# A change to a kernel

A Trainium2 kernel in raw Bass. Each change is traced through the code before it is run; then its result is given, and at the end why.

## The inputs

From the reference program:

~~~python
D_MODEL = 1024
BATCH = 1
SEQ = 256
DEPTH = 2
N_A_LAYERS = DEPTH // 2
N_B_LAYERS = DEPTH - N_A_LAYERS
D_FF = ((8 * D_MODEL // 3) + 127) // 128 * 128
CONV_WIDTH = 31
HEAD_DIM = 128
N_HEADS = D_MODEL // HEAD_DIM
MOBA_BLOCK = 256
MOBA_TOPK = 3
Q_CHUNK = 32
RMS_EPS = 1e-6
LN_EPS = 1e-5
MACARON_WEIGHT = 0.5
NEG_INF = -1e30
GRID_W = 64
NORM_EPS = 1e-6
NA_HEADS = 8
NA_HEAD_DIM = 64
NA_WIDTH = NA_HEADS * NA_HEAD_DIM
NA_KH_MAX = 8
NA_KW = 16
SSD_D_INNER = D_MODEL
SSD_HEAD_DIM = 64
SSD_HEADS = SSD_D_INNER // SSD_HEAD_DIM
SSD_GROUPS = 4
SSD_STATE = 128
SSD_CONV = 4
SSD_CHUNK = 128
SSD_CONV_DIM = SSD_D_INNER + 2 * SSD_GROUPS * SSD_STATE
DT_MIN = 0.001
DT_MAX = 0.1
EVEN_SPLITS = [NA_WIDTH, 2 * NA_WIDTH, 3 * NA_WIDTH,
               3 * NA_WIDTH + SSD_D_INNER,
               3 * NA_WIDTH + SSD_D_INNER + SSD_CONV_DIM]
EVEN_IN_WIDTH = 3 * NA_WIDTH + SSD_D_INNER + SSD_CONV_DIM + 2 * SSD_HEADS
EVEN_MIX_WIDTH = NA_WIDTH + SSD_D_INNER
def setup_inputs(seed=0):
    out = dict(first_inputs(seed))
    for name, value in second_inputs(seed + 1).items():
        if name != "x":
            out[name + "_2"] = value
    return out
def setup_inputs(seed=0):
    import zlib
    import numpy as np
    out = dict(_drawn_inputs(seed))
    spreads = {}
    factors = {'ffn_norm_post': 3.133,
     'kv_norm': 3.862,
     'even_mix_norm_2': 4.556,
     'na_q_norm_2': 8.0,
     'na_k_norm_2': 8.0,
     'na_rel_bias_2': 8.0,
     'ssd_conv_b_2': 8.0,
     'ssd_D_2': 200.0,
     'ssd_out_norm_2': 6.736,
     'odd_mix_norm_2': 8.0,
     'gqa_q_norm_2': 8.0,
     'gqa_k_norm_2': 8.0,
     'ffn_norm_2': 5.234}
    for name, (base, spread) in spreads.items():
        noise = np.random.default_rng([zlib.crc32(name.encode()), seed]).standard_normal(out[name].shape)
        drawn = base * np.exp(spread * noise) if base else spread * noise
        out[name] = __import__('jax').numpy.asarray(drawn.astype(out[name].dtype))
    for name, factor in factors.items():
        out[name] = (out[name] * factor).astype(out[name].dtype)
    return out
~~~

## The kernel

This version passes the check below. Parts that the changes do not touch are left out, as marked.

~~~python
from contextlib import ExitStack
import numpy as np
import concourse.bass as bass
from concourse import mybir
F32 = mybir.dt.float32
F32R = mybir.dt.float32r
ACT = mybir.ActivationFunctionType
ALU = mybir.AluOpType
AX = mybir.AxisListType
D = 1024
FF = 2816
NJ = FF // 256
# ... lines 13 to 17 left out
WINDOW = 160
NF = WINDOW // 2
BIG = 1.0e33
NEG = -1.0e30
GAINS = (["pre00", "post00", "mixpre0", "mixpost0", "pre01", "post01", "pre10", "post10",
# ... lines 23 to 35 left out
DFT = {"main": 0, "tail": WINDOW, "taps": 2 * WINDOW, "back": 3 * WINDOW}
N_DFT = 3 * WINDOW + 256
def fourier():
    w = 2 * np.pi * (np.arange(NF) + 0.5) / WINDOW
# ... lines 40 to 47 left out
    c[0:NF, DFT["back"]:] = np.concatenate([np.cos(a), -np.sin(a)], axis=1) * 2 / WINDOW
# ... lines 49 to 124 left out
def pack_rows(i):
    a, b = i["ffn_norm_pre"], i["ffn_norm_post"]
    v = {"pre00": a[0, 0], "post00": b[0, 0], "pre01": a[0, 1], "post01": b[0, 1],
         "pre10": a[1, 0], "post10": b[1, 0], "pre11": a[1, 1], "post11": b[1, 1],
         "mixpre0": i["mix_norm_pre"][0], "mixpre1": i["mix_norm_pre"][1],
# ... lines 130 to 142 left out
    wdt = i["even_w_in_2"][0][:, 4608:4640].reshape(8, 128, 32).transpose(1, 0, 2).reshape(128, 256)
    return np.concatenate([tiles(i["ssd_conv_w_2"][0], 16),
                           tiles(i["ssd_conv_b_2"], 16), wdt,
                           tiles(i["conv_ln_g"], 8), tiles(i["conv_ln_b"], 8)], axis=1)
def pack_bias(i):
    return np.concatenate([i["conv_b_in"][0].reshape(2, 4, 256).transpose(1, 0, 2).ravel(), i["conv_b_out"][0],
                           i["conv_b_dw"][0]])[None]
STAGES = ("a", "conv", "b", "c", "attn", "d", "even", "e", "odd", "f")
PIECES = {"a": 33, "conv": 12, "b": 33, "c": 33, "attn": 16, "d": 33, "even": 24, "e": 33, "odd": 10, "f": 33}
FIRST = {s: sum(PIECES[q] for q in STAGES[:n]) for n, s in enumerate(STAGES)}
N_PIECES = sum(PIECES.values())
ENTRY = {"a": "pre00", "conv": "mixpre0", "b": "pre01", "c": "pre10", "attn": "kv", "d": "pre11", "even": "evenmix",
         "e": "ffn0", "odd": "oddmix", "f": "ffn1"}
AFTER = {s: ENTRY[q] for s, q in zip(STAGES, STAGES[1:])}
POST = {"a": "post00", "conv": "mixpost0", "b": "post01", "c": "post10", "attn": "mixpost1", "d": "post11"}
HALF = ("a", "b", "c", "d")
LATE = {ENTRY[s] for s in "abcdef"}
def ffn_cols(f, j):
    return FIRST[f] + (3 * j - 1 if j else 0)
def ffn_rows(f, j):
    return FIRST[f] + (3 * j + 4 if j < NJ - 1 else 32)
def pair_bank(j, t):
# ... lines 165 to 170 stand in the diff
    def __init__(self, sem):
        self.sem, self.n, self.at = sem, 0, {}
    def __call__(self, *step, by=1):
        self.n += by
        assert self.at.setdefault(step, self.n) == self.n, step
        return self.sem, by
class Silent:
    def __getattr__(self, name):
        return self
    def __call__(self, *a, **k):
        return self
class Waits:
    def __init__(self, engine):
        self.engine, self.seen = engine, {}
    def wait_ge(self, steps, *step):
        if isinstance(self.engine, Silent):
            return
        n = steps.at[step]
        if self.seen.get(steps, 0) < n:
            self.engine.wait_ge(steps.sem, n)
            self.seen[steps] = n
class Room:
    pass
def spread(ap, at, n):
    dims = [list(d) for d in ap.ap]
    return bass.AP(tensor=ap.tensor, offset=ap.offset, ap=dims[:at] + [[0, n]] + dims[at:])
def build(nc, x_in, w_in, rows_in, small_in, cols_in, bias_in, taps_in, rpb_in, cst_in, out):
    ctx = ExitStack()
    with ctx:
# ... lines 200 to 206 left out
        def bank(b, n=1):
            return ps[:, 512 * b:512 * (b + n)]
# ... lines 209 to 249 left out
        with ExitStack() as early:
            cv = Room()
            cv.bhl = sb("bhl", [128, 4096], F32R, early)
            cv.W = sb("spectra", [NF, 3, D], F32, early)
# ... lines 254 to 262 left out
            with ExitStack() as ph:
# ... lines 264 to 266 left out
                cv.y = sb("cy", [NF, 2, 2, 256], F32, ph)
                cv.y2 = sb("cy2", [NF, 2, 2, 256], F32, ph)
                cv.yh = sb("cyh", [NF, 2, 2, 256], F32R, ph)
                cv.yl = sb("cyl", [NF, 2, 2, 256], F32R, ph)
# ... lines 271 to 344 left out
        squared, act_hi, silu, hT_hi = steps("squared"), steps("act_hi"), steps("silu"), steps("hT_hi")
        kept, exped, copied = steps("kept"), steps("exped"), steps("copied")
        act_lo, hT_lo, scaled, added, product = steps("act_lo"), steps("hT_lo"), steps("scaled"), steps("added"), steps("product")
# ... lines 348 to 408 left out
            def fill(self, most, done):
                while most and self.room(done):
                    self.need(self.next + 1)
                    most -= 1
# ... lines 413 to 416 left out
        def tensor_program(pe, on):
# ... lines 418 to 432 left out
            def project(name, p, t, b, emptied_by, act=(xTh, xTl), bias=None, mid=None):
                on.wait_ge(act_lo, name, t, 1)
                clear(b)
                emptied[b] = [emptied_by]
                if bias is not None:
                    mm(bank(b), ones2[:, :], bias, True, False)
                for half in range(2):
                    if p + half < HALVED:
                        on.wait_ge(lo, p + half, "half")
                    else:
                        on.wait_ge(*split_of(p + half))
                    H, L = hi_part(p + half, 4), lo_part(p + half, 4)
                    for k in range(4):
                        kk = 4 * half + k
                        if k == 2 and p + half < HALVED:
                            on.wait_ge(lo, p + half)
                        m = mm3(bank(b), act[0][:, kk, t, :], act[1][:, kk, t, :], H[:, k, :], L[:, k, :],
                                kk == 0 and bias is None, kk == 7)
                    if t == 1:
                        m.then_inc(*multiplied(p + half))
                    elif half == 1:
                        m.then_inc(*projected(p))
                    if half == 0 and mid:
                        mid()
            def project_t(name, p, act, b0, emptied_by, mid=None):
                on.wait_ge(act_lo, name, 0, 1)
                on.wait_ge(act_lo, name, 1, 1)
# ... lines 460 to 479 left out
            def down(stage, p, t, lhs, first, last, emptied_by, mid=None):
                on.wait_ge(*split_of(p))
                if first:
                    clear(2 * t, 2 * t + 1)
                H, L = hi_part(p, 2), lo_part(p, 2)
                for k in range(2):
                    if k and mid:
                        mid()
                    for half in range(2):
                        u = slice(512 * half, 512 * half + 512)
                        m = mm3(bank(2 * t + half), lhs(k)[0], lhs(k)[1], H[:, k, u], L[:, k, u],
                                first and k == 0, last and k == 1)
# ... lines 492 to 497 left out
            def turn_in(name, t):
                on.wait_ge(ident_in)
                on.wait_ge(scaled, name, t)
                for b in range(2):
                    clear(6 + b)
                    transposes(6 + b, [xn[:, t, 512 * b + 128 * k:512 * b + 128 * k + 128] for k in range(4)]).then_inc(*flipped(name, t, b))
                    emptied[6 + b] = [(act_lo, name, t, b)]
            def post_step(stage, t):
                return (product, "post", stage, t) if stage in POST else (added, stage, t)
            def ffn(f, beside=None):
                r, name = rooms[f], ENTRY[f]
                def gate(j, t, mid=None):
                    project(name, ffn_cols(f, j), t, ffn_bank(j, t), (product, f, j, t), mid=mid)
                def turn(j, ts):
                    b = turn_bank(j, ts[0])
                    clear(b)
                    for t in ts:
                        on.wait_ge(product, f, j, t)
# ... lines 516 to 532 left out
                for j in range(2, NJ - 1):
# ... lines 534 to 538 left out
                    if beside:
                        beside(j)
                j = NJ - 1
                for t in range(2):
                    gate(j, t)
                    dn(j - 1, t, lambda: turn(j, (t,)))
                    if t == 1 and f in AFTER:
                        turn_in(AFTER[f], 0)
                    dn(j, t)
            def spectrum(j):
                n = j - 4
                if 0 <= n < 4:
                    part, u = spectrum_of(n)
                    b = 7 - j % 2
                    clear(b)
                    on.wait_ge(made, "dft")
                    on.wait_ge(made, "taps")
                    h, l = (table(p, "taps", NF, NF * part) for p in (cv.dfh, cv.dfl))
                    mm3(bank(b)[0:NF, :], h, l, cv.th[:, u], cv.tl[:, u], True, True).then_inc(*formed("taps", n))
                    emptied[b] = [(copied, "spectra", n)]
            def conv():
                p0 = FIRST["conv"]
                on.wait_ge(made, "ones2")
# ... lines 562 to 571 stand in the diff
                    for part in range(2):
                        o = bank(b)[0:NF, 256 * part:256 * part + 256]
                        for kt in range(w + 1):
                            h, l = (table(p, "main" if kt == w else "tail", NF, NF * part) for p in (cv.dfh, cv.dfl))
                            m = mm3(o, h, l, cv.uh[:, j % 2, kt, :], cv.ul[:, j % 2, kt, :], kt == 0, kt == w)
                    m.then_inc(*formed("window", j, w))
                    emptied[b] = [(product, "crossed", j, w)]
                def back(j, w):
                    b = 2 + j % 2
                    clear(b)
                    o = bank(b)[:, 256 * w:256 * w + 256]
                    on.wait_ge(act_lo, "y", j, w)
                    mm(o, ones2[:, :], cv.bhl[:, 3072 + 256 * j:3328 + 256 * j], True, False)
                    for part in range(2):
                        h, l = (table(p, "back", 128, 128 * part)[0:NF, :] for p in (cv.dfh, cv.dfl))
                        m = mm3(o, h, l, cv.yh[:, w, part, :], cv.yl[:, w, part, :], False, part == 1)
                    m.then_inc(*formed("conv", j, w))
                    if j >= 2 or w:
                        emptied[b] = [(copied, "ya", j, w)]
                def both(j):
                    forward(j, 0)
                    forward(j, 1)
                glu(0, 0)
                glu(1, 0, lambda: turn_in("mixpre0", 1))
                glu(0, 1, lambda: forward(0, 0))
                glu(1, 1, lambda: forward(0, 1))
# ... lines 598 to 623 stand in the diff
                        if q % 2 == 0:
                            on.wait_ge(act_lo, "convout", t, q // 2)
                        if q == 3 and t == 1:
                            turn_in("pre01", 0)
                        if t == 0 and q == 1:
                            back(3, 1)
                        if t == 0 and q == 3:
                            begin(1)
                        on.wait_ge(*split_of(p))
                        H, L = hi_part(p, 2), lo_part(p, 2)
                        for k in range(2):
                            kk = 2 * q + k
                            for h in range(2):
                                m = mm3(bank(2 * t + h), xTh[:, kk, t, :], xTl[:, kk, t, :], H[:, k, 512 * h:512 * h + 512],
                                        L[:, k, 512 * h:512 * h + 512], False, kk == 7)
                        if t == 1:
                            m.then_inc(*multiplied(p))
                        elif q == 3:
                            m.then_inc(*tail("conv"))
                    emptied[2 * t] = emptied[2 * t + 1] = [post_step("conv", t)]
            def attn():
                p0 = FIRST["attn"]
                r = rooms["attn"]
                def v_part(j, t, mid=None):
                    project("kv", p0 + 2 * j, t, pair_bank(j, t), (copied, "vv", j, t), mid=mid)
# ... lines 649 to 673 left out
                def values(i):
# ... lines 675 to 685 left out
                    emptied[b] = [(act_lo, "omoba", i)]
                def out(q, t):
                    on.wait_ge(act_lo, "omoba", q)
# ... lines 689 to 718 left out
            def even():
                p0 = FIRST["even"]
                def z_part(j, t, mid=None):
                    project("evenmix", p0 + 2 * j, t, pair_bank(j, t), (silu, "z", j, t), mid=mid)
# ... lines 723 to 737 left out
                def state_products(t):
                    on.wait_ge(silu, "xc", 3)
# ... lines 740 to 746 left out
                def qk_part(j, t):
                    project("evenmix", p0 + 12 + 2 * j, t, 6 + t, (made, "qk", j, t))
# ... lines 749 to 753 left out
                def x_turn(b):
                    on.wait_ge(silu, "xc", 5 + 2 * b)
# ... lines 756 to 759 left out
                def decays(u):
# ... lines 761 to 763 left out
                    for r in range(2):
                        clear(2 + r)
                        mm(bank(2 + r), ev.trir[:, 0, :], spread(ev.trir[:, 1 + r, :], 1, 4), True, False)
# ... lines 767 to 769 left out
                    for r in range(2):
                        g = 64 * r + 32 * l
                        mm(bank(2 + r), ev.trir[g:g + 32, 4, :], spread(ev.selr[g:g + 32, 4 * q:4 * q + 4], 2, 128), False, True).then_inc(*formed("decay", u, r))
# ... lines 773 to 787 left out
                def crossing(l):
# ... lines 789 to 795 left out
                    emptied[0] = emptied[1] = [(product, "off", l)]
                def v_part(t):
                    project("evenmix", p0 + 16, t, 6 + t, (copied, "vn", t))
                def turn_ssd(l):
                    on.wait_ge(made, "ssd_out", l)
                    b0 = 2 if l else 6
                    for b in range(2):
                        clear(b0 + b)
                        transposes(b0 + b, [xn[:, l, 512 * b + 128 * k:512 * b + 128 * k + 128] for k in range(4)]).then_inc(*flipped("ssd", l, b))
                        emptied[b0 + b] = [(act_lo, "ssd", l, b)]
                def scores(i):
# ... lines 807 to 809 left out
                    for hh in range(2):
                        mm(bank(6 + hh), ev.trir[:, 0, :], spread(ev.winr[:, :], 1, 8), True, False)
# ... lines 812 to 827 left out
                def values(i):
# ... lines 829 to 835 left out
                    emptied[5] = [(act_lo, "ohood", i)]
                def out_ssd(q, t, mid=None):
                    on.wait_ge(act_lo, "ssd", t, 1)
                    down("even", p0 + 18 + q, t, lambda k: (xTh[:, 2 * q + k, t, :], xTl[:, 2 * q + k, t, :]), q == 0, False, None, mid)
                def out_hood(q, t):
                    on.wait_ge(act_lo, "ohood", 2 * q + 1)
# ... lines 842 to 848 left out
                on.wait_ge(act_lo, "evenmix", 1, 1)
# ... lines 850 to 926 left out
            def odd():
                p0 = FIRST["odd"]
                r = rooms["odd"]
                def kv_part(t):
                    project("oddmix", p0, t, 2 * t, (copied, "vg", t))
                def q_part(t, mid=None):
                    project("oddmix", p0 + 2, t, 1 + 2 * t, (roped, "qg", 0, t), mid=mid)
# ... lines 934 to 978 left out
                def values(i):
# ... lines 980 to 987 left out
                    emptied[b] = [(act_lo, "ogqa", i)]
                def out(i, t):
                    p, k = p0 + 6 + i // 2, i % 2
                    on.wait_ge(act_lo, "ogqa", i)
# ... lines 992 to 1064 left out
            conv()
# ... lines 1066 to 1073 left out
        def xn_free(stage, t):
            return {"conv": (act_lo, "convout", t, 1), "attn": (flipped, "mixpre1", t, 1), "even": (flipped, "ssd", t, 1)}.get(
# ... lines 1076 to 1085 left out
        def input_free(stage):
            return {"conv": (multiplied, FIRST["conv"] + 11), "attn": (multiplied, FIRST["attn"] + 15),
                    "even": (multiplied, FIRST["even"] + 23), "odd": (multiplied, FIRST["odd"] + 9)}.get(
                stage, (multiplied, ffn_cols(stage, NJ - 1) + 1) if stage in rooms else None)
        def scalar_program(act, on):
# ... lines 1091 to 1135 left out
            def tables(j):
# ... lines 1137 to 1147 left out
                if 0 <= n < 4:
                    part, u = spectrum_of(n)
                    src = bank(7 - j % 2)[0:NF, :]
                    on.wait_ge(formed, "taps", n)
                    if part:
                        act.activation(cv.W[:, 1, u], src, ACT.Copy, scale=-1.0)
                    act.activation(cv.W[:, 2 * part, u], src, ACT.Copy).then_inc(*copied("spectra", n))
            def ffn(f, free, beside=None):
                r, name, p0 = rooms[f], ENTRY[f], FIRST[f]
                def gate(j, t):
# ... lines 1158 to 1161 left out
                    act.activation(r.sg[:, j % 2, t, :], bank(ffn_bank(j, t))[:, 0:256], ACT.Silu, scale=stat(("r", name, t))).then_inc(*silu(f, j, t))
                def turn(j, ts):
# ... lines 1164 to 1168 left out
                    src = bank(b).rearrange("p (f t n) -> p f t n", f=2, t=2)[:, :, u, :]
                    act.activation(r.hTh[:, j % 2, :, u, :], src, ACT.Copy).then_inc(*hT_hi(f, j, ts[0]))
# ... lines 1171 to 1183 left out
                for j in range(2, NJ - 1):
# ... lines 1185 to 1189 left out
                    ring.need(p + 3)
                    turn(j, (0, 1))
                    ring.fill(1, p + 3)
                    if beside:
                        beside(j)
                j = NJ - 1
                ring.need(p0 + 33)
                gate(j, 0)
                turn(j, (0,))
                ring.fill(1, p0 + 29)
                seam(f, 0, p0 + 29)
                gate(j, 1)
                ring.fill(1, p0 + 31)
                turn(j, (1,))
                if f in AFTER:
                    turn_in(AFTER[f], 0, free=input_free(f))
                ring.fill(1, p0 + 31)
                seam(f, 1, p0 + 32)
            def conv():
                p0 = FIRST["conv"]
                def glu(j, t):
# ... lines 1211 to 1217 stand in the diff
                        on.wait_ge(formed, "window", j - 2, 1)
                    act.activation(cv.uh[:, j % 2, t, :], cv.u[:, j % 2, t, :], ACT.Copy).then_inc(*act_hi("u", j, t))
                def y_hi(j, w):
                    on.wait_ge(made, "y", j, w)
                    if j:
                        on.wait_ge(formed, "conv", j - 1, w)
                    act.activation(cv.yh[:, w, :, :], cv.y[:, w, :, :], ACT.Copy).then_inc(*act_hi("y", j, w))
                def keep(j):
                    on.wait_ge(formed, "conv", j, 1)
                    act.activation(cv.ya[:, :, 256 * j:256 * j + 256], halves(2 + j % 2, 2), ACT.Copy).then_inc(*copied("ya", j, 1))
                def keep_half(j, w):
                    on.wait_ge(formed, "conv", j, w)
                    act.activation(cv.ya[:, w, 256 * j:256 * j + 256], bank(2 + j % 2)[:, 256 * w:256 * w + 256], ACT.Copy).then_inc(*copied("ya", j, w))
                def begin(t, b):
                    u = xn[:, t, 512 * b:512 * b + 512].rearrange("p (k n) -> p k n", k=4)
                    on.wait_ge(cols_in_)
                    on.wait_ge(flipped, "convout", t, b)
                    on.wait_ge(flipped, "mixpre0", t, 1)
                    for k in range(4):
                        c = 4 * b + k
                        g, a = COLS["lng"][0] + c, COLS["lnb"][0] + c
                        s = act.activation(u[:, k, :], bank(6 + b)[:, 128 * k:128 * k + 128], ACT.Silu, bias=cols[:, a:a + 1], scale=cols[:, g:g + 1])
                    s.then_inc(*silu("conv", t, b))
                    on.wait_ge(silu, "conv", t, b)
                    on.wait_ge(multiplied, p0 + 7)
                    act.activation(xTh[:, 4 * b:4 * b + 4, t, :], u, ACT.Copy).then_inc(*act_hi("convout", t, b))
                ring.need(p0 + 2)
                glu(0, 0)
                ring.fill(2, p0)
                ring.need(p0 + 4)
                turn_in("mixpre0", 1, free=input_free("a"))
                u_hi(0, 0)
                glu(1, 0)
                u_hi(1, 0)
                ring.fill(2, p0)
                y_hi(0, 0)
                glu(0, 1)
                u_hi(0, 1)
                ring.fill(2, p0 + 2)
                glu(1, 1)
                y_hi(0, 1)
                u_hi(1, 1)
                ring.fill(2, p0 + 4)
                ring.need(p0 + 8)
                glu(2, 0)
                u_hi(2, 0)
                keep(0)
# ... lines 1265 to 1284 stand in the diff
                y_hi(3, 1)
                begin(0, 1)
                keep_half(3, 1)
                ring.need(p0 + 12)
                ring.fill(1, p0 + 8)
                begin(1, 0)
                begin(1, 1)
                seam("conv", 0, p0 + 8)
                ring.fill(1, p0 + 9)
                ring.fill(1, p0 + 10)
                turn_in("pre01", 0, free=(multiplied, p0 + 10))
                ring.fill(1, p0 + 11)
                seam("conv", 1, p0 + 12)
            def attn():
                p0 = FIRST["attn"]
                r = rooms["attn"]
                def v_part(j, t):
                    on.wait_ge(*filled(p0 + 2 * j, t))
                    act.activation(at.vv[:, t, 512 * j:512 * j + 512], bank(pair_bank(j, t)), ACT.Copy).then_inc(*copied("vv", j, t))
                def heads(what, p, dst, j, b0, n, scale):
                    h = 4 * j + 2 * n
                    on.wait_ge(*(projected, p) if n == 0 else used(p))
# ... lines 1307 to 1376 left out
            def head_stat(dst, src, n, *name):
                act.activation(dst, src.rearrange("p (h d) -> p h d", d=64), ACT.Square).then_inc(*squared(*name))
            def even():
# ... lines 1380 to 1383 left out
                def z_part(j, t):
                    on.wait_ge(*filled(p0 + 2 * j, t))
                    act.activation(ev.zs[:, t, 512 * j:512 * j + 512], bank(pair_bank(j, t)), ACT.Silu).then_inc(*silu("z", j, t))
# ... lines 1387 to 1409 left out
                def gate(i, n):
                    ch = 4 * GROUPS[i] + 2 * n
                    on.wait_ge(convolved, "xp", i, n)
                    act.activation(ev.xc[:, ch:ch + 2, :], ev.xc[:, ch:ch + 2, :], ACT.Silu).then_inc(*silu("xc", 2 * i + n))
# ... lines 1414 to 1491 left out
                on.wait_ge(act_lo, "evenmix", 0, 1)
# ... lines 1493 to 1701 left out
            conv()
            ffn("b", (multiplied, FIRST["conv"] + 11))
# ... lines 1704 to 1710 left out
        def vector_program(dve, on):
# ... lines 1712 to 1742 left out
            def post_scale(stage, t):
# ... lines 1744 to 1753 left out
                STT(tmp[:, :], bank(2 * t, 2), stat(("r", "post", stage, t)), gain(POST[stage]), ALU.mult, ALU.mult).then_inc(*product("post", stage, t))
                on.wait_ge(product, "post", stage, t)
                TT(x[:, t, :], x[:, t, :], tmp[:, :], ALU.add).then_inc(*added(stage, t))
            def turn_in(name, t, dst=(xTh, xTl)):
                for b in range(2):
                    on.wait_ge(act_hi, name, t, b)
                    u = slice(4 * b, 4 * b + 4)
                    TT(dst[1][:, u, t, :], halves(6 + b), dst[0][:, u, t, :].bitcast(F32), ALU.subtract).then_inc(*act_lo(name, t, b))
# ... lines 1762 to 1785 left out
            def ffn(f, beside=None):
                r, name, p0 = rooms[f], ENTRY[f], FIRST[f]
                def gate(j, t):
                    on.wait_ge(silu, f, j, t)
                    STT(r.hb[:, j % 2, t, :], bank(ffn_bank(j, t))[:, 256:512], stat(("r", name, t)), r.sg[:, j % 2, t, :], ALU.mult, ALU.mult).then_inc(*product(f, j, t))
                def turn(j, ts):
                    u = slice(ts[0], ts[-1] + 1)
                    src = bank(turn_bank(j, ts[0])).rearrange("p (f t n) -> p f t n", f=2, t=2)[:, :, u, :]
                    on.wait_ge(hT_hi, f, j, ts[0])
                    TT(r.hTl[:, j % 2, :, u, :], src, r.hTh[:, j % 2, :, u, :].bitcast(F32), ALU.subtract).then_inc(*hT_lo(f, j, ts[0]))
# ... lines 1796 to 1808 left out
                for j in range(2, NJ - 1):
# ... lines 1810 to 1817 left out
                    if beside:
                        beside(j)
                j = NJ - 1
                ring.need(p0 + 33)
                gate(j, 0)
                turn(j, (0,))
                ring.fill(1, p0 + 29)
                post_scale(f, 0)
                late = f in AFTER and AFTER[f] in LATE
                if late:
                    pre_scale(AFTER[f], f, 0)
                gate(j, 1)
                if f in AFTER and not late:
                    pre_scale(AFTER[f], f, 0)
                turn(j, (1,))
                ring.fill(1, p0 + 31)
                if f in AFTER:
                    turn_in(AFTER[f], 0)
                ring.fill(1, p0 + 31)
                seam(f, 1, p0 + 32)
            def conv():
                p0 = FIRST["conv"]
# ... lines 1840 to 1846 stand in the diff
                def straight(j, w):
# ... lines 1848 to 1856 stand in the diff
                    TT(cv.y[:, w, :, :], cv.y[:, w, :, :], cv.y2[:, w, :, :], ALU.add).then_inc(*made("y", j, w))
                def filtered(j, w):
                    straight(j, w)
                    across(j, w)
                def y_lo(j, w):
                    on.wait_ge(act_hi, "y", j, w)
                    TT(cv.yl[:, w, :, :], cv.y[:, w, :, :], cv.yh[:, w, :, :].bitcast(F32), ALU.subtract).then_inc(*act_lo("y", j, w))
                def moments(j, ts=(0, 1)):
                    for t in ts:
                        on.wait_ge(copied, "ya", j, t if j >= 2 else 1)
                        bs = stat(("bn", t), 24)
                        dve.bn_stats(bs[:, 6 * j:6 * j + 6], cv.ya[:, t, 256 * j:256 * j + 256]).then_inc(*made("bn", t, j))
                def deviation(t):
                    on.wait_ge(made, "bn", t, 3)
                    dve.bn_aggr(stat(("mv", t), 2), stat(("bn", t), 24)).then_inc(*made("mv", t))
                def normal(t):
                    on.wait_ge(made, "mv", t)
                    on.wait_ge(rstd, "ln", t)
                    for b in range(2):
                        u = cv.ya[:, t, 512 * b:512 * b + 512]
                        TS(u, u, stat(("mv", t), 2)[:, 0:1], stat(("r", "ln", t)), ALU.subtract, ALU.mult).then_inc(*kept("ya", t, b))
                def begin(t, b):
                    u = xn[:, t, 512 * b:512 * b + 512].rearrange("p (k n) -> p k n", k=4)
                    on.wait_ge(act_hi, "convout", t, b)
                    v = slice(4 * b, 4 * b + 4)
                    TT(xTl[:, v, t, :], u, xTh[:, v, t, :].bitcast(F32), ALU.subtract).then_inc(*act_lo("convout", t, b))
                ring.need(p0 + 2)
                glu(0, 0)
                ring.fill(2, p0)
                ring.need(p0 + 4)
                turn_in("mixpre0", 1)
                u_lo(0, 0)
                glu(1, 0)
                u_lo(1, 0)
                ring.fill(2, p0)
                filtered(0, 0)
                glu(0, 1)
                y_lo(0, 0)
                u_lo(0, 1)
                ring.fill(2, p0 + 2)
                filtered(0, 1)
                glu(1, 1)
                y_lo(0, 1)
                u_lo(1, 1)
                ring.fill(2, p0 + 4)
                ring.need(p0 + 8)
                filtered(1, 0)
                filtered(1, 1)
                glu(2, 0)
# ... lines 1906 to 1938 stand in the diff
                normal(1)
                ring.fill(1, p0 + 8)
                begin(1, 0)
                begin(1, 1)
                seam("conv", 0, p0 + 8)
                ring.fill(1, p0 + 9)
                turn_in("pre01", 0)
                ring.fill(1, p0 + 10)
                ring.fill(1, p0 + 11)
                seam("conv", 1, p0 + 12)
            def attn():
                p0 = FIRST["attn"]
                r = rooms["attn"]
                def scores(i):
                    on.wait_ge(scored, "moba", i)
                    on.wait_ge(const_in["dm"])
                    if i >= 3:
                        on.wait_ge(turned, "moba", i - 3, 1)
                    for t in range(2):
                        n, a = 128 * (t + 1), 12 * (i % 3) + 6 * t
                        P = r.sc[:, i % 3, t, :, 0:n]
                        S = bank(2 * i, 2).rearrange("p (h t n) -> p h t n", h=2, t=2)[:, :, t, 0:n]
# ... lines 1961 to 1975 left out
                def values(i):
                    on.wait_ge(act_hi, "omoba", i)
                    d = slice(2 * i, 2 * i + 2)
                    TT(xTl[:, d, :, :], bank(moba_out(i)).rearrange("p (h t n) -> p h t n", h=2, t=2), xTh[:, d, :, :].bitcast(F32), ALU.subtract).then_inc(*act_lo("omoba", i))
# ... lines 1980 to 2021 left out
            def head_scale(dst, src, n, *name):
                on.wait_ge(rstd, *name)
                TT(dst, src.rearrange("p (h d) -> p h d", d=64), spread(stat(("r", *name), n), 2, 64), ALU.mult).then_inc(*made(*name))
            def even():
# ... lines 2026 to 2043 left out
                def steps_begin():
# ... lines 2045 to 2047 left out
                    TT(d3[0], bank(3)[:, 0:64].rearrange("p (t n) -> p t n", t=2), spread(db, 1, 2), ALU.add).then_inc(*made("dt"))
# ... lines 2049 to 2058 left out
                def steps_end():
# ... lines 2060 to 2066 left out
                    STT(d3[1], d3[0], -1.0, spread(d[7][:, 0:32], 1, 2), ALU.mult, ALU.mult).then_inc(*made("a"))
                    on.wait_ge(made, "a")
                    on.wait_ge(copied, "masks")
                    dve.tensor_copy(a2.rearrange("p (m u h) -> p m u h", u=2, h=16),
                                    spread(d[1].rearrange("p (m h) -> p m h", h=16), 2, 2)).then_inc(*made("a2"))
                def sums():
# ... lines 2073 to 2082 left out
                    TT(ev.rows[:, :, :], spread(ev.act[:, 2, :], 1, 16), spread(ev.sel[:, 0:16], 2, 128), ALU.mult).then_inc(*made("rows"))
# ... lines 2084 to 2088 left out
                def qk_scale(j, t):
                    dst = heads(ev.qn[:, t, :])
                    on.wait_ge(rstd, "qk", j, t)
                    v = TT(dst, heads(bank(6 + t)), spread(stat(("r", "qk", j, t), 8), 2, 64), ALU.mult)
                    v.then_inc(*made("qk", j, t))
                    if j == 0:
                        on.wait_ge(made, "gqk")
                        on.wait_ge(made, "qk", j, t)
                        TT(dst, dst, spread(ev.gqk[:, :], 1, 8), ALU.mult).then_inc(*made("qkg", j, t))
# ... lines 2098 to 2101 left out
                def entering(l):
                    on.wait_ge(copied, "xs", 1 - l, 1)
                    on.wait_ge(made, "dte")
                    TT(xe_of(l).rearrange("p (h d) -> p h d", d=64), heads(xn[:, 1 - l, :]), spread(ev.dte[:, l, :], 2, 64), ALU.mult).then_inc(*made("xe", l))
                def steps_x(u):
# ... lines 2107 to 2110 left out
                    for r in range(2):
                        v = TT(heads(ev.xd[:, u % 2, r, :]), heads(xn[:, l, 256 * q:256 * q + 256]),
                               spread(d3[0][:, l, 16 * r + 4 * q:16 * r + 4 * q + 4], 2, 64), ALU.mult)
                    v.then_inc(*made("xd", u))
                def weigh(u):
                    l, q = u // 4, u % 4
                    on.wait_ge(copied, "cb", 1)
                    for r in range(2):
                        on.wait_ge(exped, "decay", u, r)
                        TT(M_of(u, r), M_of(u, r), spread(ev.cb[:, l, q, 128 * l:128 * l + 128], 1, 4), ALU.mult).then_inc(*weighed("ssd", u, r))
                def crossed(l):
# ... lines 2122 to 2124 left out
                    TT(heads(tmp[:, :]), heads(bank(0, 2)), spread(ev.dec[:, 1 - l, :], 2, 64), ALU.mult).then_inc(*product("off", l))
                def skipped(l):
# ... lines 2127 to 2129 left out
                    TT(heads(xn[:, l, :]), heads(xn[:, l, :]), spread(Dk, 2, 64), ALU.mult).then_inc(*made("xk", l))
                    on.wait_ge(made, "xk", l)
                    on.wait_ge(product, "off", l)
                    TT(xn[:, l, :], xn[:, l, :], tmp[:, :], ALU.add).then_inc(*made("ssd_skip", l))
                def gated(l):
# ... lines 2135 to 2139 left out
                    on.wait_ge(silu, "z", 1, l)
# ... lines 2141 to 2150 left out
                def turn_ssd(l):
                    for b in range(2):
                        on.wait_ge(act_hi, "ssd", l, b)
                        u = slice(4 * b, 4 * b + 4)
                        TT(xTl[:, u, l, :], halves((2 if l else 6) + b), xTh[:, u, l, :].bitcast(F32), ALU.subtract).then_inc(*act_lo("ssd", l, b))
# ... lines 2156 to 2183 left out
                def values(i):
                    on.wait_ge(act_hi, "ohood", i)
                    TT(ev.oTl[:, i, :, :], bank(5)[:, 0:256].rearrange("p (t n) -> p t n", t=2), ev.oTh[:, i, :, :].bitcast(F32), ALU.subtract).then_inc(*act_lo("ohood", i))
# ... lines 2187 to 2287 left out
            def odd():
                p0 = FIRST["odd"]
                r = rooms["odd"]
                def tables_of_gains():
                    on.wait_ge(const_in["cs"])
                    on.wait_ge(small_in_)
                    on.wait_ge(act_lo, "oddmix", 0, 1)
                    for m, name in enumerate(("gq", "gk")):
                        g64 = small[:, SMALL[name][0]:SMALL[name][0] + 64]
                        turned64 = bass.AP(tensor=g64.tensor, offset=g64.offset + 1, ap=[list(g64.ap[0]), [0, 2], [2, 32], [-1, 2]])
                        TT(od.gcs[:, m, 0, :, :], od.cs[:, 0, :, :], spread(g64, 1, 2), ALU.mult)
# ... lines 2299 to 2302 left out
                def rope(m, src, n, t, dst, *name):
                    a, b = (r_[:, 0:64 * n].rearrange("p (h d) -> p h d", d=64) for r_ in (od.r1, od.r2))
                    sw = bass.AP(tensor=src.tensor, offset=src.offset + 1, ap=[list(src.ap[0]), [64, n], [2, 32], [-1, 2]])
# ... lines 2306 to 2309 left out
                    TT(b.rearrange("p h (m u) -> p h m u", u=2), sw, spread(od.gcs[:, m, 1, t, :].rearrange("p (m u) -> p m u", u=2), 1, n), ALU.mult)
                    TT(a, src, spread(od.gcs[:, m, 0, t, :], 1, n), ALU.mult).then_inc(*made("rope", *name))
# ... lines 2312 to 2348 left out
                def values(i):
                    on.wait_ge(act_hi, "ogqa", i)
                    TT(xTl[:, i, :, :], bank(gqa_out(i))[:, 0:256].rearrange("p (t n) -> p t n", t=2), xTh[:, i, :, :].bitcast(F32), ALU.subtract).then_inc(*act_lo("ogqa", i))
# ... lines 2352 to 2402 left out
            conv()
# ... lines 2404 to 2411 left out
        def gpsimd_program(pool, on):
# ... lines 2413 to 2431 left out
            def conv():
# ... lines 2433 to 2435 left out
                seam("conv")
            def even():
                on.wait_ge(act_lo, "evenmix", 0, 1)
# ... lines 2439 to 2474 left out
            conv()
# ... lines 2476 to 2482 left out
        def sync_program(sp, on):
# ... lines 2484 to 2494 left out
            def gain_used(name):
                post = {g: s for s, g in POST.items()}
                return (product, "post", post[name], 1) if name in post else (made, "ssd_out", 1) if name == "ssdnorm" else (scaled, name, 1)
            def load_gains(first, last):
                for i in range(first, last + 1):
                    if i >= NGAIN:
                        on.wait_ge(*gain_used(GAINS[i - NGAIN]))
                    sp.dma_start(gains[:, i % NGAIN, :], spread(rows_in[i, :], 0, 128)).then_inc(*gain_in[i % NGAIN](GAINS[i], by=16))
# ... lines 2503 to 2505 left out
            def nab_load(i):
# ... lines 2507 to 2514 left out
                for r in range(4):
                    for j in range(4):
                        off = 2 * i * 465 + (j - r + 7) * 31 - 48
                        src = bass.AP(tensor=rpb_in.tensor, offset=off, ap=[[1, 64], [465, 2], [1, 64]])
                        sp.dma_start(dst[64 * (r % 2):64 * (r % 2) + 64, r // 2, :, 64 * j:64 * j + 64], src).then_inc(*nab_in[i](i, by=16) if (r, j) == (3, 3) else nab_in[i](i, r, j, by=16))
# ... lines 2520 to 2523 left out
            sp.dma_start(small[:, :], spread(small_in[0, :], 0, 128)).then_inc(*small_in_(by=16))
# ... lines 2525 to 2529 left out
            sp.dma_start(cv.brow[:, :], spread(bias_in[0, 3072:4096], 0, 2)).then_inc(*bias_in_[2](by=16))
            on.wait_ge(squared, "pre00", 1)
            sp.dma_start(tmp[0:2, :], spread(bias_in[0, 2048:3072], 0, 2)).then_inc(*bias_in_[1](by=16))
            fetch(10)
            on.wait_ge(flipped, "pre00", 1, 1)
            sp.dma_start(xn[0:2, :, :], spread(bias_in[0, 0:2048], 0, 2).rearrange("p (t n) -> p t n", t=2)).then_inc(*bias_in_[0](by=16))
# ... lines 2536 to 2543 left out
            on.wait_ge(act_lo, "kv", 0, 1)
# ... lines 2545 to 2551 left out
            on.wait_ge(act_lo, "evenmix", 0, 1)
# ... lines 2553 to 2564 left out
            on.wait_ge(act_lo, "oddmix", 0, 1)
# ... lines 2566 to 2606 left out
~~~

## The check

Each version is built for the chip and then run in the instruction-level simulator with its race detector on. The run must end, and the outputs must be finite and agree with the reference within bounds. A version can fail by a data race, a semaphore race, a deadlock, NaN or inf, wrong values, a read of memory that it has not written, or a refusal by the build. The simulator fills memory that was never written with NaN and refuses most reads of bytes that still belong to an earlier tile.

## Change 1, to the kernel above

~~~diff
--- before.py
+++ after.py
@@ -165,6 +165,10 @@
     return 4 * (1 - t) + j
 def ffn_bank(j, t):
     return (2 + j if t else 4 + j) if j < 2 else 4 + t
+def conv_bank(j, t):
+    return ffn_bank(j, t) if j < 2 else 2 + j
+def window_bank(j, w):
+    return 4 if (j, w) == (3, 1) else 6 + w
 def turn_bank(j, t):
     return 6 + (j + t) % 2
 class Steps:
@@ -562,10 +566,10 @@
                 on.wait_ge(made, "bias", 7)
                 on.wait_ge(made, "dft")
                 def glu(j, t, mid=None):
-                    project("mixpre0", p0 + 2 * j, t, ffn_bank(j, t), (product, "conv", j, t),
+                    project("mixpre0", p0 + 2 * j, t, conv_bank(j, t), (product, "conv", j, t),
                             bias=cv.bhl[:, 512 * j:512 * j + 512], mid=mid)
                 def forward(j, w):
-                    b, first = 6 + w, True
+                    b = window_bank(j, w)
                     clear(b)
                     for kt in range(w + 1):
                         on.wait_ge(act_lo, "u", j, kt)
@@ -598,26 +602,28 @@
                 glu(2, 0, lambda: both(1))
                 back(0, 0)
                 back(0, 1)
-                glu(2, 1)
+                glu(3, 0, lambda: forward(2, 0))
                 back(1, 0)
                 back(1, 1)
-                forward(2, 0)
-                glu(3, 0, lambda: forward(2, 1))
+                glu(2, 1, lambda: forward(3, 0))
                 back(2, 0)
-                glu(3, 1, lambda: forward(3, 0))
+                def middle():
+                    forward(2, 1)
+                    back(3, 0)
+                glu(3, 1, middle)
                 back(2, 1)
-                back(3, 0)
-                forward(3, 1)
-                def begin(t):
+                def begin(t, beside=None):
                     for b in range(2):
                         on.wait_ge(kept, "ya", t, b)
                         clear(6 + b)
                         transposes(6 + b, [cv.ya[:, t, 512 * b + 128 * k:512 * b + 128 * k + 128] for k in range(4)]).then_inc(*flipped("convout", t, b))
                         emptied[6 + b] = [(silu, "conv", t, b)]
+                    if beside:
+                        beside()
                     clear(2 * t, 2 * t + 1)
                     for h in range(2):
                         mm(bank(2 * t + h), ones2[:, :], cv.bhl[:, 2048 + 512 * h:2560 + 512 * h], True, False)
-                begin(0)
+                begin(0, lambda: forward(3, 1))
                 for t in range(2):
                     for q in range(4):
                         p = p0 + 8 + q
@@ -1211,7 +1217,7 @@
                     on.wait_ge(*filled(p0 + 2 * j, t))
                     if j >= 2:
                         on.wait_ge(act_lo, "u", j - 2, t)
-                    act.activation(cv.u[:, j % 2, t, :], bank(ffn_bank(j, t))[:, 256:512], ACT.Sigmoid).then_inc(*silu("glu", j, t))
+                    act.activation(cv.u[:, j % 2, t, :], bank(conv_bank(j, t))[:, 256:512], ACT.Sigmoid).then_inc(*silu("glu", j, t))
                 def u_hi(j, t):
                     on.wait_ge(product, "conv", j, t)
                     if j >= 2:
@@ -1265,20 +1271,21 @@
                 y_hi(1, 0)
                 y_hi(1, 1)
                 ring.fill(1, p0 + 4)
+                glu(3, 0)
+                y_hi(2, 0)
+                u_hi(3, 0)
+                keep(1)
+                ring.fill(1, p0 + 5)
                 glu(2, 1)
+                keep_half(2, 0)
                 u_hi(2, 1)
-                keep(1)
-                y_hi(2, 0)
-                ring.fill(2, p0 + 6)
-                glu(3, 0)
-                u_hi(3, 0)
+                y_hi(3, 0)
+                ring.fill(1, p0 + 6)
+                keep_half(3, 0)
                 y_hi(2, 1)
-                keep_half(2, 0)
-                y_hi(3, 0)
                 glu(3, 1)
+                u_hi(3, 1)
                 keep_half(2, 1)
-                u_hi(3, 1)
-                keep_half(3, 0)
                 on.wait_ge(pooled, "mhalf")
                 act.activation(stat("table"), mhalf[:, 0:1], ACT.Silu)
                 begin(0, 0)
@@ -1840,7 +1847,7 @@
                 def glu(j, t):
                     on.wait_ge(silu, "glu", j, t)
                     u = cv.u[:, j % 2, t, :]
-                    TT(u, u, bank(ffn_bank(j, t))[:, 0:256], ALU.mult).then_inc(*product("conv", j, t))
+                    TT(u, u, bank(conv_bank(j, t))[:, 0:256], ALU.mult).then_inc(*product("conv", j, t))
                 def u_lo(j, t):
                     on.wait_ge(act_hi, "u", j, t)
                     TT(cv.ul[:, j % 2, t, :], cv.u[:, j % 2, t, :], cv.uh[:, j % 2, t, :].bitcast(F32), ALU.subtract).then_inc(*act_lo("u", j, t))
@@ -1848,9 +1855,11 @@
                     u = slice(256 * j, 256 * j + 256)
                     on.wait_ge(formed, "window", j, w)
                     on.wait_ge(copied, "spectra", 3)
-                    TT(cv.y[:, w, :, :], bank(6 + w)[0:NF, :].rearrange("p (a n) -> p a n", a=2), spread(cv.W[:, 0, u], 1, 2), ALU.mult).then_inc(*product("straight", j, w))
+                    if j:
+                        on.wait_ge(act_lo, "y", j - 1, w)
+                    TT(cv.y[:, w, :, :], bank(window_bank(j, w))[0:NF, :].rearrange("p (a n) -> p a n", a=2), spread(cv.W[:, 0, u], 1, 2), ALU.mult).then_inc(*product("straight", j, w))
                 def across(j, w):
-                    src = bank(6 + w)[0:NF, :]
+                    src = bank(window_bank(j, w))[0:NF, :]
                     crossed = bass.AP(tensor=src.tensor, offset=src.offset + 256, ap=[list(src.ap[0]), [-256, 2], [1, 256]])
                     TT(cv.y2[:, w, :, :], crossed, cv.W[:, 1:3, 256 * j:256 * j + 256], ALU.mult).then_inc(*product("crossed", j, w))
                     on.wait_ge(product, "crossed", j, w)
@@ -1906,33 +1915,33 @@
                 u_lo(2, 0)
                 y_lo(1, 0)
                 y_lo(1, 1)
+                ring.fill(1, p0 + 4)
+                filtered(2, 0)
                 moments(0)
-                ring.fill(1, p0 + 4)
+                glu(3, 0)
+                y_lo(2, 0)
+                u_lo(3, 0)
+                moments(1)
+                filtered(3, 0)
+                ring.fill(1, p0 + 5)
                 glu(2, 1)
                 u_lo(2, 1)
-                moments(1)
-                filtered(2, 0)
-                y_lo(2, 0)
-                ring.fill(1, p0 + 6)
+                y_lo(3, 0)
+                moments(2, (0,))
                 filtered(2, 1)
-                glu(3, 0)
-                u_lo(3, 0)
-                y_lo(2, 1)
-                ring.fill(1, p0 + 6)
-                moments(2, (0,))
-                filtered(3, 0)
-                y_lo(3, 0)
-                glu(3, 1)
-                moments(2, (1,))
-                u_lo(3, 1)
                 moments(3, (0,))
                 deviation(0)
+                y_lo(2, 1)
+                glu(3, 1)
                 normal(0)
+                u_lo(3, 1)
+                moments(2, (1,))
+                begin(0, 0)
                 straight(3, 1)
                 across(3, 1)
-                begin(0, 0)
                 y_lo(3, 1)
                 begin(0, 1)
+                ring.fill(1, p0 + 6)
                 moments(3, (1,))
                 deviation(1)
                 ring.need(p0 + 12)
~~~

### Trace

1. Hunks, in order.
   - New `conv_bank(j, t)`: (0,0)=4, (1,0)=5, (0,1)=2, (1,1)=3, j=2 gives 4, j=3 gives 5. New `window_bank(j, w)`: 6+w, but 4 for (3,1).
   - PE: `glu` and `forward` use these. The issue order changes: `glu(3,0)` before `glu(2,1)`, `forward(3,0)` before `forward(2,1)`, `middle` inside `glu(3,1)`, and `forward(3,1)` inside `begin(0)` after the transposes.
   - ACT: `glu` bank; new order of `glu`, `y_hi`, `u_hi`, `keep`; fills become 1 at p0+5 and 1 at p0+6.
   - DVE: `glu` bank; `straight` gains a wait on `act_lo "y", j-1, w`; both window readers use `window_bank`; new order.

2. Bank names. Every touch of a glu bank (PE `project`, ACT sigmoid, DVE `TT`) now says `conv_bank`. The window readers `straight` and `across` both say `window_bank`, as `forward` does. The removed local `first` is not used in `forward`'s matmuls, whose start flag is `kt == 0`. Names agree on all three engines.

3. Bank reuse on PE, with `clear` taken to wait on the `emptied` entry (its body is left out).
   - Bank 4: `glu(2,0)`, then `glu(2,1)` behind (product,conv,2,0), then `forward(3,1)` behind (product,conv,2,1), then stage b behind (product,crossed,3,1).
   - Bank 5: `glu(3,0)` behind product 1,0; `glu(3,1)` behind product 3,0.
   - Bank 6: windows (1,0), (2,0), (3,0), each behind the previous crossed, then the transposes behind crossed 3,0.
   - Bank 7: windows (1,1), (2,1), then transposes behind crossed 2,1.
   - Bank 2: `back(0,*)`, `back(2,0)` behind (copied,ya,0,1), `back(2,1)` behind (copied,ya,2,0).
   - Bank 3: `back(1,*)`, `back(3,0)` behind ya 1,1, `back(3,1)` behind ya 3,0.
   Since j=2 and j=3 each keep one bank for both t, could ACT and DVE read one bank together? Sigmoid on bank 4 for (2,1) follows PE's refill, which followed DVE's product 2,0, and DVE's product 2,1 waits on `silu "glu"`. They cannot meet.

4. Accumulation bits. The Trainium skill's PSUM page says a `first_mm` clears bits over the whole bank and written quadrants, not data. Could an open group lose its bits? Open groups while `mid` runs: `glu(3,0)` in bank 5 with window bank 6; `glu(2,1)` in 4 with 6; `glu(3,1)` in 5 with 7 and 3. All are different banks. `back(2,0)` is complete before `back(2,1)` starts in bank 2, and its values survive as data and are already copied.

5. Deadlock, first part. PE `glu(3,0)`: half 0, then `forward(2,0)`, which needs `u_lo(2,0)` and crossed 1,0; DVE issues both before `filtered(2,0)`. ACT has done `keep(0)` and y_hi(1,*) and waits in `glu(3,0)` on projected p0+6; that arrives. DVE: `filtered(2,0)`, `moments(0)` (keep(0) done), `glu(3,0)`. ACT `y_hi(2,0)` needs made y 2,0 and formed conv 1,0; the latter is `back(1,0)`, needing y_lo(1,0), done. ACT `u_hi(3,0)` needs product 3,0, given by DVE before `y_lo(2,0)`. `keep(1)` needs `back(1,1)`. `moments(1)` follows. This part closes.

6. Deadlock, second part. PE `glu(2,1)` half 0 increments multiplied(p0+4), then `forward(3,0)` needs `u_lo(3,0)`: issued before DVE's `moments(1)`. DVE `filtered(3,0)` waits for this window. ACT and DVE `fill(1, p0+5)` can ask at most for piece p0+4's release, which comes before the mid. PE finishes, so ACT `glu(2,1)` runs. `keep_half(2,0)` needs `back(2,0)`, with y_lo(2,0) done. `u_hi(2,1)` needs DVE `glu(2,1)`, placed after `filtered(3,0)`; `y_hi(3,0)` needs made y 3,0 and conv 2,0. Both are present.

7. Third part. PE `middle`: `forward(2,1)` needs `u_lo(2,1)`; `back(3,0)` needs `y_lo(3,0)`. DVE issues those two straight after `glu(2,1)`, and ACT's `u_hi(2,1)` and `y_hi(3,0)` precede `keep_half(3,0)`. DVE `moments(2,(0,))` then `filtered(2,1)`; ACT `y_hi(2,1)`; DVE `moments(3,(0,))` has ya 3,0, then `y_lo(2,1)`. PE half 1 of `glu(3,1)` lets ACT `glu(3,1)` run; DVE `glu(3,1)`, then ACT `u_hi(3,1)`. `back(2,1)` needs y_lo(2,1), so `keep_half(2,1)` follows, feeding `moments(2,(1,))`.

8. Tail. PE `begin(0)` waits for kept ya 0, given by `normal(0)`, which depends on mv 0 and rstd ln 0 but not on window (3,1). The rstd producer is left out; mv 0 is still made before mv 1. PE then issues `forward(3,1)`, needing `u_lo(3,1)`, which DVE issues before its `begin(0,0)`. DVE `begin(0,0)` needs only ACT's `begin(0,0)`. Then `straight(3,1)`, `across(3,1)`, ACT `y_hi(3,1)`, DVE `y_lo(3,1)`, ACT `begin(0,1)`, DVE `begin(0,1)`. PE `back(3,1)` at q=1 precedes the wait on p0+9, and `keep_half(3,1)` feeds `moments(3,(1,))`. No cycle is seen.

9. Do the SBUF rewrites hold under the new order?
   - `cv.y[w]`: `filtered(3,0)` follows y_lo(2,0), and the added wait on `act_lo "y", j-1, w` orders completion; y_lo itself waited on act_hi, so ACT's read is over. For (2,1) the wait is on y_lo(1,1). `cv.y2` is covered too, since made y precedes that chain.
   - `cv.yh/yl[w]`: `y_hi(j,w)` waits for formed conv j-1,w; y_lo waits on act_hi.
   - `cv.u`: sigmoid (2,1) waits for act_lo u 0,1; (3,0) for u 1,0. `uh/ul`: `u_hi` waits for window j-2,1, which is the last reader of that parity. `forward(2,0)` reads only kt=0, so `u_hi(2,1)` filling kt=1 does not disturb it.
   - `xTh`: ACT `begin` waits for multiplied p0+7, the end of `glu(3,1)`.
   - `cv.ya[:,0]`: `normal(0)` follows bn 0,3, hence every keep for t=0 and every earlier bn read.

10. Weights. Both engines run `ring.need(p0+8)` before `glu(2,0)`, so p0+6 and p0+7 are split before the early `glu(3,0)`. Could p0+4 be overwritten while `glu(2,1)` is pending? The first fill is capped at done=p0+4, and p0+5 only after piece p0+4; the ring body is left out, but each cap matches PE's multiplied order, which stays 4,5,6,7. projected order stays p0+4, p0+6. DVE's late `fill(1, p0+6)` comes before PE must have the last pieces, with `need(p0+12)` after `back(3,1)`.

11. Semaphore counts. `Steps` numbers increments in program order per engine; product, act_lo and made in these hunks stay on DVE, copied, silu and act_hi on ACT, formed on PE. No added increment changes owner. bn for t=1 is still 0,1,2,3 before `deviation(1)`.

12. Weighing. No fault was found. The riskiest new access is `forward(3,1)` in bank 4, closed by `clear(4)` on product conv 2,1 and by `emptied[4]` = crossed 3,1. The rewrite of `cv.y` by the early `filtered(3,0)` is closed by the added `act_lo` wait. What remains open lies in omitted ring lines. The forecast is a pass.

Verdict before the run: it passes the check (chance of passing: 88 in 100).

### Result

The version passed the check. It also gave the right result on a Trainium2 chip.

## Why change 1 passed

A near version failed with a data race:

~~~text
RaceCondition: Single-core race (core 0)
WRITE(cy) without proper synchronization with prior op READ(cy) which is DVE instruction #148, but this WRITE is only synchronized with DVE instructions through #147.
Prior Instruction I-10514 : DVE TensorTensor wait:S[s_act_hi]>=16 out=[dt.float32r@cyl_set:[[1024, 80], [1, 512]]] in=[dt.float32@cy_set:[[1024, 80], [1, 512]], dt.float32@cyh_set:[[1024, 80], [1, 512]]] op=AluOpType.subtract  update:S[s_act_lo]++1
[cut]
~~~

From that version to this one:

~~~diff
--- before.py
+++ after.py
@@ -168,4 +168,6 @@
 def conv_bank(j, t):
     return ffn_bank(j, t) if j < 2 else 2 + j
+def window_bank(j, w):
+    return 4 if (j, w) == (3, 1) else 6 + w
 def turn_bank(j, t):
     return 6 + (j + t) % 2
@@ -568,5 +570,5 @@
                             bias=cv.bhl[:, 512 * j:512 * j + 512], mid=mid)
                 def forward(j, w):
-                    b, first = 6 + w, True
+                    b = window_bank(j, w)
                     clear(b)
                     for kt in range(w + 1):
@@ -1854,7 +1856,9 @@
                     on.wait_ge(formed, "window", j, w)
                     on.wait_ge(copied, "spectra", 3)
-                    TT(cv.y[:, w, :, :], bank(6 + w)[0:NF, :].rearrange("p (a n) -> p a n", a=2), spread(cv.W[:, 0, u], 1, 2), ALU.mult).then_inc(*product("straight", j, w))
+                    if j:
+                        on.wait_ge(act_lo, "y", j - 1, w)
+                    TT(cv.y[:, w, :, :], bank(window_bank(j, w))[0:NF, :].rearrange("p (a n) -> p a n", a=2), spread(cv.W[:, 0, u], 1, 2), ALU.mult).then_inc(*product("straight", j, w))
                 def across(j, w):
-                    src = bank(6 + w)[0:NF, :]
+                    src = bank(window_bank(j, w))[0:NF, :]
                     crossed = bass.AP(tensor=src.tensor, offset=src.offset + 256, ap=[list(src.ap[0]), [-256, 2], [1, 256]])
                     TT(cv.y2[:, w, :, :], crossed, cv.W[:, 1:3, 256 * j:256 * j + 256], ALU.mult).then_inc(*product("crossed", j, w))
~~~

The easiest break is on the Vector engine at `straight(2, 0)`, which rewrites `cv.y[:, 0]` after `y_lo(1, 0)` reads it. Before the change, the PE queue issued `back(1, 0)` and `back(1, 1)` ahead of `forward(2, 0)`. Each waits on `act_lo "y"`, so `formed "window", 2, 0` implied that the read was done. Now `forward(2, 0)` runs inside `glu(3, 0)`, ahead of both. Its latest needed `act_lo` step is `u_lo(2, 0)`, issued just before `y_lo(1, 0)`.

The near version's message fits this: the write is synchronized through #147, and the read is #148. The read waits for `s_act_hi` >= 16. Counting two increments per `turn_in` call (four for pre00, four for mixpre0; the ACT body is left out), then u00, u10, y00, u01, y01, u11, u20, gives 15, so `y_hi(1, 0)` is 16. The message does not name the write's instruction; `straight(2, 0)` is likely.

The passing version adds `on.wait_ge(act_lo, "y", j - 1, w)`, which waits for that read's own increment. The deciding rule comes from the message: issue order on the Vector engine does not order a write after an earlier read; a wait or an explicit drain must. The Trainium skill's VectorE page measures only the read-after-write form.

The trace in hindsight. Step 9 decided it, by quoting the added wait on `act_lo "y", j-1, w`. It tests (3,0) and (2,1), and step 12 names (3,0), but neither treats (2,0), the likely failing site. At (3,0) window (3,0) already waits for `u_lo(3, 0)`, issued after `y_lo(2, 0)`; at (2,1) window (2,1) waits for `u_lo(2, 1)`, after `y_lo(1, 1)`. So only (2,0) needed the line. Steps 3, 8 and 10 rested on left-out lines: the `clear` body, the rstd producer and the ring body. The pass settles those doubts for this version.

To carry over. When a producer on another engine is issued earlier, list the waits that stood ahead of it and check whether they alone told an engine that its own earlier read of a reused buffer was complete.
